# A change to a kernel

A Trainium2 kernel in raw Bass. Each change is traced through the code before it is run; then its result is given, and at the end why.

## The inputs

From the reference program:

~~~python
D_MODEL = 1024
BATCH = 1
SEQ = 512
DEPTH = 1
D_CONV = D_MODEL
CONV_K = 3
HEAD_DIM = 64
N_HEADS = D_MODEL // HEAD_DIM
N_KV_HEADS = 4
GROUP = N_HEADS // N_KV_HEADS
D_ATTN = N_HEADS * HEAD_DIM
D_KV = N_KV_HEADS * HEAD_DIM
WINDOW = 128
BLOCK = 128
ROPE_THETA = 10000.0
D_FF = 2816
N_MOD = 9
EPS = 1e-6
ADA_INIT = 0.5
NEG_INF = -1e30
IN_SPLITS = [D_CONV, D_CONV, D_CONV, D_ATTN, D_KV, D_KV, D_MODEL, D_MODEL]
IN_OFFSETS = [int(o) for o in np.cumsum(IN_SPLITS)[:-1]]
D_IN = int(sum(IN_SPLITS))
MIX_WIDTH = D_MODEL
NSA_WIDTH = MIX_WIDTH // 2
NSA_HEAD_DIM = 64
NSA_HEADS = NSA_WIDTH // NSA_HEAD_DIM
NSA_KV_HEADS = 2
NSA_GROUP = NSA_HEADS // NSA_KV_HEADS
NSA_KV_WIDTH = NSA_KV_HEADS * NSA_HEAD_DIM
CMP_STRIDE = 16
CMP_BLOCK = 2 * CMP_STRIDE
CMP_HIDDEN = 4 * NSA_HEAD_DIM
SEL_BLOCK = 64
N_SELECT = 16
WINDOW_2 = 512
Q_BLOCK = 128
FORCED_SCORE = 1.0e4
MLSTM_WIDTH = MIX_WIDTH - NSA_WIDTH
MLSTM_HEADS = 4
MLSTM_V_DIM = MLSTM_WIDTH // MLSTM_HEADS
def setup_inputs(seed=0):
    out = dict(first_inputs(seed))
    for name, value in second_inputs(seed + 1).items():
        if name != "x":
            out[name + "_2"] = value
    return out
def setup_inputs(seed=0):
    import zlib
    import numpy as np
    out = dict(_drawn_inputs(seed))
    spreads = {}
    factors = {'g_ffn1': 4.738,
     'sinks': 8.0,
     'g_ffn2': 4.909,
     'cmp_pos_k_2': 52.788,
     'cmp_pos_v_2': 7.582,
     'conv_b_2': 6.631,
     'mlstm_norm_2': 3.897,
     'mix_norm_post_2': 3.607,
     'xattn_norm_pre_2': 4.443,
     'mem_norm_2': 2.742,
     'xattn_norm_post_2': 13.285,
     'ffn_norm_pre_2': 11.202,
     'ffn_norm_post_2': 22.535}
    for name, (base, spread) in spreads.items():
        noise = np.random.default_rng([zlib.crc32(name.encode()), seed]).standard_normal(out[name].shape)
        drawn = base * np.exp(spread * noise) if base else spread * noise
        out[name] = __import__('jax').numpy.asarray(drawn.astype(out[name].dtype))
    for name, factor in factors.items():
        out[name] = (out[name] * factor).astype(out[name].dtype)
    return out
~~~

## The kernel

This version passes the check below. Parts that the changes do not touch are left out, as marked.

~~~python
from contextlib import ExitStack
import numpy as np
import concourse.bass as bass
from concourse import mybir
F32 = mybir.dt.float32
F32R = mybir.dt.float32r
ALU = mybir.AluOpType
ACT = mybir.ActivationFunctionType
AX = mybir.AxisListType.X
P = 128
S = 512
D = 1024
DT = D // P
NT = S // P
FF = 2816
FT = FF // P
MEM = 256
HD = 64
# ... lines 19 to 27 left out
AT, NB = {}, 0
for _name, _n in SECTIONS:
    AT[_name] = NB
# ... lines 31 to 33 left out
ADA_BLOCKS = 9 * DT // 2
ADA_FIRST = 8
# ... lines 36 to 41 left out
def used(b):
    return b + START + 1 - (4 if not isinstance(b, int) else sum(c <= b for c in CMP))
# ... lines 44 to 51 left out
CONSTS = (("ident", 128), ("rot", 128), ("swap", 128), ("tri", 512), ("cos", 512), ("sin", 512),
# ... lines 53 to 57 left out
NDIST = S + P
class Joined:
    def __init__(self, first, second):
        self.first, self.second = first, second
    def __getitem__(self, at):
        rows, t, cut = at
        return (self.first if t < NT else self.second)[rows, t, cut]
class Steps:
    def __init__(self, sem, names):
        self.sem, self.names, self.given = sem, names, 0
        assert len(set(names)) == len(names)
    def one(self, name):
        assert self.names[self.given] == name, (name, self.names[self.given])
        self.given += 1
        return 1
    def at(self, name):
        return self.names.index(name) + 1
def build(nc, ten):
    ctx = ExitStack()
    with ctx:
        def sem(name):
            return ctx.enter_context(nc.semaphore(name))
        def alloc(stack, name, shape, dt=F32):
            return stack.enter_context(nc.sbuf_tensor(name, shape, dt))
# ... lines 82 to 87 stand in the diff
        halfnorm = sb("halfnorm", [P, 4])
        c_act = sb("c_act", [P, DT])
# ... lines 90 to 94 left out
        with ExitStack() as s:
            t_hi3 = alloc(s, "t_hi3", [P, 3, 4, 256], F32R)
        x = sb("x", [P, DT, S])
        with ExitStack() as s:
            ada_slots = [alloc(s, f"ada_slot{b}", [P, 2, D]) for b in range(4)]
        with ExitStack() as s:
            tail_gain, tail_sq = alloc(s, "tail_gain", [P, DT, S]), alloc(s, "tail_sq", [P, 4, S])
        with ExitStack() as s:
# ... lines 103 to 109 left out
        with ExitStack() as s:
# ... lines 111 to 114 left out
        with ExitStack() as s:
# ... lines 116 to 119 left out
        with ExitStack() as s:
# ... lines 121 to 124 left out
        with ExitStack() as s:
            alloc(s, "consts_hole", [P, KAT["tri"]])
            s_lo31 = alloc(s, "s_lo31", [P, 3, 4, P], F32R)
# ... lines 128 to 133 stand in the diff
        ps = ctx.enter_context(nc.psum_tensor("ps", [P, 8, S], F32))
        nmx = [sb(f"nmx{k}", [P, 2]) for k in range(3)]
# ... lines 136 to 138 left out
        with ExitStack() as s:
# ... lines 140 to 143 left out
        with ExitStack() as s:
            hid_hi, hid_lo = alloc(s, "hid_hi", [P, 8, S], F32R), alloc(s, "hid_lo", [P, 8, S], F32R)
            y = alloc(s, "y", [P, DT, S])
            with ExitStack() as t:
# ... lines 148 to 151 left out
            with ExitStack() as t:
# ... lines 153 to 162 left out
            with ExitStack() as t:
# ... lines 164 to 171 left out
                with ExitStack() as r:
                    pt1 = [alloc(r, f"pt1_{k}", [P, 2, 256]) for k in range(2)]
                    sc1 = [alloc(r, f"sc1_{k}", [P, 2, 272]) for k in range(3)]
# ... lines 175 to 199 left out
        with ExitStack() as s:
# ... lines 201 to 219 left out
            mo = alloc(s, "mo", [P, 4, S])
            with ExitStack() as t:
                pt2 = [alloc(t, f"pt2_{k}", [P, 2, S]) for k in range(2)]
# ... lines 223 to 227 left out
                sc2 = [normed_pair, act32, square_pair]
# ... lines 229 to 237 left out
        with ExitStack() as s:
# ... lines 239 to 245 left out
            with ExitStack() as t:
                sc3 = [*(alloc(t, f"sc3_{k}", [P, 2, 256]) for k in range(2)), normed2[0]]
                pt3 = [alloc(t, "pt3", [P, 2, 256]), normed2[1]]
        ada_slots += ada_raw
        assert len(ada_slots) == ADA_FIRST
        scratch = nc.dram_tensor("bias_rows", (8, P, NDIST), F32, kind="Internal").ap()
        def col(name, i=0, n=1):
            return cols[:, CAT[name] + i:CAT[name] + i + n]
        def const(name, n=None):
            width = dict(CONSTS)[name] if n is None else n
# ... lines 256 to 269 left out
        block_done, block_used = sem("block_done"), sem("block_used")
# ... lines 271 to 296 left out
        scores_ready, biased, sink_set = sem("scores_ready"), sem("biased"), sem("sink_set")
        exp_done, probs_ready, turned = sem("exp_done"), sem("probs_ready"), sem("turned")
        pt_ready, pv_done = sem("pt_ready"), sem("pv_done")
        out_hi, out_lo = sem("out_hi"), sem("out_lo")
# ... lines 301 to 309 left out
        ca = Steps(sem("cmp_act"), ["gsig", "gT", "kvs", "hi0", "hi1", "hidden0", "mq", "hidden1",
# ... lines 311 to 332 left out
        items = [("local", j, n, 0) for j in range(8) for n in range(NT)]
        L1 = len(items)
        items += [("sparse", j, n, br) for j in range(4) for n in range(NT) for br in range(3)]
        L2 = len(items)
        items += [("cross", h, pair, 0) for h in range(4) for pair in range(2)]
        L3 = len(items)
        def nkeys(g):
            ph, j, n, br = items[g]
            if ph == "local":
                return 128 if n == 0 else 256
            if ph == "sparse":
# ... lines 344 to 358 stand in the diff
                return [(j, sums_bank(g))] if n == NT - 1 else []
            if ph == "sparse":
                return [(j, sums_bank(g))] if (n, br) == (NT - 1, 2) else []
            return [(2 * j + e, sums_bank(g) + e) for e in range(2)] if n == 1 else []
        outs_before = [sum(len(out_tiles(i)) for i in range(g)) for g in range(L3 + 1)]
        def fill_half(r):
            return r // 8, (r // 4) % 2, r % 4
        def fill_parts(g):
            ph, j, n, br = items[g]
            if ph == "local":
                return [g]
            r = 8 * j + 2 * n + br + 1
            return [r] if br and r < 32 else []
        def first_parts(g0):
            return range(2) if items[g0][0] == "sparse" else range(0)
        def hid_base(ffn, third):
            return ffn * FT + 8 * third + (8 if ffn else 0)
# ... lines 376 to 386 stand in the diff
        def nth(b):
            return SEVEN.index(b)
        def quad(k, row, column):
            bank = (2 * k, 2 * k + 1, 4 + 2 * k, 5 + 2 * k)[row]
            return ps[:, bank, HALF * column:HALF * column + HALF]
        def quad_row(k, row):
            bank = (2 * k, 2 * k + 1, 4 + 2 * k, 5 + 2 * k)[row]
            return ps[:, bank, :].rearrange("p (a n) -> p a n", a=2)
# ... lines 395 to 420 left out
        def _(sp):
# ... lines 422 to 462 left out
            late = (ADA_BLOCKS - ADA_FIRST) // 2
# ... lines 464 to 490 left out
        def _(pe):
# ... lines 492 to 515 left out
            def seven_products(p, k, idx, offset):
# ... lines 517 to 519 left out
                early, late = token_half(0), token_half(1)
                gate, up = slice(0, P), slice(P, 2 * P)
                w, s2, ahi, alo = (w_hi[k], w_lo[k]), (s_hi[k], s_lo[k]), act_hi, act_lo
                def product(out, left, right):
                    for t in range(4):
                        lh, ll = left(0, t), left(1, t)
                        rh, rl = right(0, t), right(1, t)
                        mm(out, lh, rh, t == 0, False)
                        mm(out, lh, rl, False, False)
                        last = mm(out, ll, rh, False, t == 3)
                    return last
# ... lines 531 to 548 left out
                product(quad(k, 0, 1), weight(0, up), tokens(0, late)).then_inc(block_done, 1)
            def last_block(b, hi, lo, tiles=DT, offset=0, begin=None):
                k = b % 2
                pe.wait_ge(split_lo, b + 1)
                pe.wait_ge(block_used, used(b) - START)
# ... lines 554 to 697 left out
            def token_tail(b, tiles):
# ... lines 699 to 723 left out
                for k in range(2):
                    pe.wait_ge(split_lo, b + k + 1)
                    pe.wait_ge(block_used, used(b + k) - START)
# ... lines 727 to 747 left out
            def ffn(idx, b0, act_base, offset=0, begin=None, paired=False, tail=False):
# ... lines 749 to 752 left out
                for third, n in enumerate(THIRDS):
                    s = (b0 + 12 * third) // 2
                    for first, end in gu_loops(n, ada):
# ... lines 756 to 770 left out
                        if g is not None:
# ... lines 772 to 784 left out
                            last_block(2 * s + 3, hid_hi, hid_lo, tiles=n, begin=begin)
                    g = next(groups, None)
# ... lines 787 to 793 stand in the diff
                    if c == 0 and u == 0:
                        pe.wait_ge(split_lo, b + 1)
                        if m:
                            pe.wait_ge(block_used, used(b - 1))
                    if c == 0 and u == 1:
                        pe.wait_ge(half_used, halves[0])
                    if AT["mv"] <= b < AT["mv"] + 2:
# ... lines 801 to 824 stand in the diff
                    for a in range(2):
                        out = scores_of(g, a)
                        half = slice(64 * a, 64 * a + 64)
                        cut = slice(n * P, n * P + P)
                        if ph == "local":
                            k0 = P * (n - 1) if n else 0
                            last = mm3(out, hid_hi[half, j, cut], hid_lo[half, j, cut],
                                       k1_hi[half, j // 4, k0:k0 + nk], k1_lo[half, j // 4, k0:k0 + nk])
                        elif ph == "sparse" and br == 0:
                            mm(out, nq_hi[half, j, cut].bitcast(F32), kcmp[half, 0:nk], True, False)
                            last = mm(out, nq_lo[half, j, cut].bitcast(F32), kcmp[half, 0:nk], False,
                                      True)
                        elif ph == "sparse":
                            last = mm3(out, nq_hi[half, j, cut], nq_lo[half, j, cut],
                                       kk_hi[half, br - 1, 0:nk], kk_lo[half, br - 1, 0:nk])
                        else:
                            i = 2 * n + a
                            cut = slice(i * P, i * P + P)
                            for e in range(2):
                                t = 2 * j + e
                                last = mm3(out, qx_hi[:, t, cut], qx_lo[:, t, cut], mn_hi[:, t, :],
                                           mn_lo[:, t, :], e == 0, e == 1)
# ... lines 847 to 854 stand in the diff
                                                       sc(g)[:, a, k:k + w], ident)
                    last.then_inc(turned, 1)
                def product(g):
                    ph, j, n, br = items[g]
                    pe.wait_ge(pt_ready, g + 1)
                    if ph == "cross":
                        if n == 0 and j >= 2:
                            pe.wait_ge(out_lo, outs_before[g] - 2)
                        for a in range(2):
                            m = (2 * n + a) * P
                            for e in range(2):
                                for i in range(2):
                                    f = j * 256 + e * P
                                    last = mm(ps[:, sums_bank(g) + e, m:m + P], vx[:, i, f:f + P],
                                              pt(g)[:, a, i * P:i * P + P], i == 0, i == 1)
                        last.then_inc(pv_done, 1)
# ... lines 871 to 878 stand in the diff
                            out = ps[64 * a:64 * a + 64, sums_bank(g), n * P:n * P + P]
                            if ph == "local":
                                f = (j // 4) * P + 64 * a
                                v = v1[:, (n - 1 if n else 0) + i, f:f + 64]
                                start, stop = i == 0, i == len(tiles) - 1
                            elif br == 0:
                                v = vcmp[0:w, 64 * a:64 * a + 64]
                                start, stop = True, False
                            else:
                                f = (br - 1) * P + 64 * a
                                v = vv[:, i, f:f + 64]
                                start, stop = False, br == 2 and i == len(tiles) - 1
# ... lines 891 to 918 stand in the diff
            for k in range(START):
# ... lines 920 to 923 left out
            for pair in range(4):
# ... lines 925 to 927 left out
                for first, end in ((0, S), (S, NDIST)):
                    for u in range(2):
                        rows = slice(64 * u, 64 * u + 33)
                        last = mm(ps[:, k + 2 * u + first // S, 0:end - first],
                                  relb[rows, 2 * pair + u, :], selector[rows, first:end])
# ... lines 933 to 974 left out
            pe.wait_ge(out_lo, outs_before[L1])
# ... lines 976 to 986 left out
            pe.wait_ge(block_used, used(AT["misc"]) - START)
# ... lines 988 to 992 left out
            def shift_forget():
                pe.wait_ge(block_used, used(AT["misc"]))
                mm(ps[0:P - FROW, 6, :], ident[:, FROW:P], irow[:]).then_inc(mp.sem, mp.one("shift"))
            block_tm(AT["vv"] // 2, 0, act_hi, act_lo, between=shift_forget)
            wait(ca, "gsig")
# ... lines 998 to 1001 left out
            pe.wait_ge(block_used, used(AT["kvc"]))
# ... lines 1003 to 1024 left out
            wait(ca, "kvs")
# ... lines 1026 to 1028 left out
            def query_piece(first, end):
                b = AT["nqb"]
                if first == 0:
                    pe.wait_ge(split_lo, b + 1)
                    pe.wait_ge(block_used, used(AT["mq"]))
# ... lines 1034 to 1043 left out
            wait(ca, "hidden1")
            wait(ca, "gT")
# ... lines 1046 to 1051 left out
            wait(ca, "hiddenT")
# ... lines 1053 to 1065 left out
            pe.wait_ge(block_used, used(AT["mk"]))
            def score(c):
                h, kb, e = mlstm_item(c)
                half = slice(64 * e, 64 * e + 64)
                mm(ps[:, SCORE_BANKS[c % 4], 0:S - kb * P], mqk[half, 2 + h // 2, kb * P:kb * P + P],
                   mqk[half, h // 2, kb * P:S]).then_inc(mp.sem, mp.one(f"scores{c}"))
            def maximum(h, bank):
                row = slice(32 * h, 32 * h + 1)
                mm(ps[:, bank, :], ones[row, :], frow[row, :]).then_inc(mp.sem, mp.one(f"max{h}"))
# ... lines 1075 to 1078 left out
            def mlstm_begin(i):
                if i == 0:
                    wait(md, "run")
                    pe.wait_ge(block_used, used(AT["mv"] + 1))
                    maximum(0, 7)
                if i == 1:
                    pe.wait_ge(biased, L2 - 1)
# ... lines 1086 to 1091 left out
            pe.wait_ge(pt_ready, L2)
            score(2)
            score(3)
            pe.wait_ge(out_lo, outs_before[L2])
# ... lines 1096 to 1125 left out
            def piece(b, first, end):
                k = b % 2
                if first == 0:
                    pe.wait_ge(split_lo, b + 1)
                    pe.wait_ge(block_used, used(b) - START)
# ... lines 1131 to 1202 left out
        def _(act):
            norms = [0]
            count = {"normed": 0, "half": 0}
            def fn(out, in_, func=ACT.Copy, **kw):
                return nc.scalar.activation(out, in_, func, **kw)
# ... lines 1208 to 1235 left out
            def take_root(blocks=NT):
                act.wait_ge(ms_ready, norms[0])
                fn(root[:, 0:blocks], ps[:, 4, 0:blocks], ACT.Sqrt, bias=eps[:, 0:1],
                   scale=1.0 / D).then_inc(root_ready, 1)
            def prenorm(shift=None, first=0, end=DT, after=None, full=None):
                for t in range(first, end):
# ... lines 1242 to 1248 left out
                    else:
                        fn(act_hi[:, t, :], gained[t % 4], ACT.Identity,
                           bias=shift[:, t:t + 1]).then_inc(act32_ready, 1)
            def prenorm_full(shift):
                def keep(t):
                    fn(act_full[:, t, :], gained[t % 4], ACT.Identity,
                       bias=shift[:, t:t + 1]).then_inc(full_ready, 1)
                for t in range(DT):
                    act.wait_ge(normed_ready, count["normed"] + 1)
                    count["normed"] += 1
                    fn(act_hi[:, t, :], gained[t % 4], ACT.Identity,
                       bias=shift[:, t:t + 1]).then_inc(act32_ready, 1)
# ... lines 1261 to 1263 left out
            def ffn_seven(idx, b0, source):
                t_hi, t_raw, t1_raw = t_high_of[idx], t_raw_of[idx], t1_raw_of[idx]
                s_hi, turn = s_high_of[idx], int(idx == 2)
# ... lines 1267 to 1293 left out
                for third, n in enumerate(THIRDS):
                    b = b0 + 12 * third
                    for j in range(n):
# ... lines 1297 to 1303 left out
                        act.wait_ge(block_used, used(b))
# ... lines 1305 to 1321 left out
            def gained_squares(t, source, name="g_final", use=0):
                scale = col(name, t)
                if t == 0:
                    fn(gsum[:], source, ACT.Square, scale=scale).then_inc(gsq_ready, 1)
                elif t < DT - 2:
                    if t >= 3:
                        act.wait_ge(gsum_step, 5 * use + t - 2)
                    fn(gsquare[t % 2][:], source, ACT.Square, scale=scale).then_inc(gsq_ready, 1)
            def token_tail(b0, tiles):
                def gain_y(m, h=None):
                    cut = slice(0, S) if h is None else token_half(h)
                    fn(tail_gain[:, m, cut], y[:, m, cut],
                       scale=col("fpost", m)).then_inc(tail_gained, 1)
# ... lines 1335 to 1338 left out
                def half_root(h):
                    act.wait_ge(ms_ready, norms[0] + h)
                    fn(root[:, 2 * h:2 * h + 2], ps[:, 4, 2 * h:2 * h + 2], ACT.Sqrt, bias=eps[:, 0:1],
                       scale=1.0 / D).then_inc(root_ready, 1)
                act.wait_ge(block_used, used(b0))
# ... lines 1344 to 1352 left out
                act.wait_ge(block_used, used(b0 + 1))
# ... lines 1354 to 1375 left out
            def ffn(b0, source, gained=False, second_split=False, tail=False):
                for third, n in enumerate(THIRDS):
# ... lines 1378 to 1394 left out
                    elif tail:
# ... lines 1396 to 1398 left out
            def residual_squares(b0, source, gained=False, prepared=False):
                for q in range(4):
# ... lines 1401 to 1407 left out
                    act.wait_ge(block_used, used(b))
                    for t in (2 * q, 2 * q + 1):
                        if t != 6:
                            squares(t, source[:, t, :])
                        if gained is True:
                            gained_squares(t, source[:, t, :])
# ... lines 1414 to 1433 stand in the diff
                    target = {"local": hid_hi, "sparse": nq_hi, "cross": act_hi}[items[g][0]]
                    for t, bank in out_tiles(g):
                        act.wait_ge(pv_done, g + 1)
                        fn(target[:, t, :], ps[:, bank, :]).then_inc(out_hi, 1)
                def hi_quarter(r):
                    m, quarter = divmod(r, 8)
                    if quarter < 4:
                        p, k = divmod(fill + m + 1, 2)
                        if quarter == 0:
                            act.wait_ge(raw_in[k], 16 * (p + 1))
                            act.wait_ge(block_done, 2 * p + k + 1)
                        cut = slice(2 * quarter, 2 * quarter + 2)
                        last = fn(w_hi[k][:, cut, :], raw[k][:, cut, :])
# ... lines 1447 to 1468 stand in the diff
            act.wait_ge(cols_in, 16)
            fn(c_act[:], col("c", 0, DT), ACT.Silu).then_inc(c_ready, 1)
            def bias_rows(pair):
                act.wait_ge(brow_sum, pair + 1)
                for u in range(2):
                    k = 4 * (pair % 2) + 2 * u
                    fn(biasrow[2 * pair + u][:], ps[:, k:k + 2, :].rearrange("p a n -> p (a n)")[:, 0:NDIST],
                       scale=-1.0).then_inc(brow_copied, 1)
# ... lines 1477 to 1522 left out
            for r in range(5):
# ... lines 1524 to 1526 left out
                if r == 0:
                    act.wait_ge(block_used, used(b - 1))
                if r >= 2:
                    act.wait_ge(rot_sum, r - 1)
                fn(unrot[b % 2][:], ps[:, 2 * (b % 2):2 * (b % 2) + 2, :],
                   scale=-HD ** -0.5 if r < 4 else 1.0).then_inc(unrot_ready, 1)
# ... lines 1533 to 1539 left out
            act.wait_ge(block_used, used(AT["attnproj"] - 1))
# ... lines 1541 to 1554 left out
            fn(root[:], twosum[:], ACT.Sqrt, scale=1.0 / D).then_inc(root_ready, 1)
# ... lines 1556 to 1559 left out
            act.wait_ge(block_used, used(AT["misc"]))
            fn(gsig[:], irow[:], ACT.Sigmoid).then_inc(ca.sem, ca.one("gsig"))
# ... lines 1562 to 1564 left out
            fn(square[0], square[1], ACT.Ln, bias=ones[:, 0:1]).then_inc(ma.sem, ma.one("ln"))
            hi_next(AT["kk"])
            wait(cp, "gateT")
            fn(gT[:], ps[:, 6, :].rearrange("p (i n) -> p i n", n=P)).then_inc(ca.sem, ca.one("gT"))
            wait(cp, "swap")
            fn(kvs[:], ps[:, 4:6, :]).then_inc(ca.sem, ca.one("kvs"))
# ... lines 1571 to 1578 left out
            fn(cb_hi[0][:], cb[:]).then_inc(ca.sem, ca.one("hi0"))
            act.wait_ge(block_done, done(AT["nqa"]))
            fn(nq_hi[:, 0:2, :], ps[:, 0:2, :], scale=-HD ** -0.5).then_inc(qk_hi, 1)
            hi_next(AT["mq"])
            wait(cd, "cb1")
            fn(cb_hi[1][:], cb[:]).then_inc(ca.sem, ca.one("hi1"))
            def hidden(e):
                act.wait_ge(block_done, done(CMP[2 * e + 1]))
                fn(hc[0:62, e, :], ps[0:62, 4 + e, 0:256], ACT.Silu) \
                    .then_inc(ca.sem, ca.one(f"hidden{e}"))
            def convolved(e, name):
                wait(cd, f"conv{e}")
                for u in range(2):
                    last = fn(mqk[:, 2 * e + u, :], usum[:, u, :], ACT.Silu,
                              bias=col("conv2b", 2 * e + u))
                last.then_inc(ca.sem, ca.one(name))
# ... lines 1595 to 1604 left out
            rows = scratch.rearrange("h p n -> h (p n)")[:, P - 1:P - 1 + P * (NDIST - 1)]
# ... lines 1606 to 1608 left out
            fn(hcT.rearrange("p e i n -> p (e i) n"),
               ps[:, 6, 0:256].rearrange("p (a n) -> p a n", n=64)[:, :, 0:62]) \
                .then_inc(ca.sem, ca.one("hiddenT"))
            convolved(1, "mk")
            act.wait_ge(block_done, done(AT["nqb"]))
            fn(nq_hi[:, 2:4, :], ps[:, 2:4, :], scale=-HD ** -0.5).then_inc(qk_hi, 1)
            def negated(h, bank):
                wait(mp, f"max{h}")
                fn(nmax[h][:], ps[:, bank, :], scale=-1.0).then_inc(ma.sem, ma.one(f"nmax{h}"))
# ... lines 1618 to 1632 left out
            def mlstm_begin(i):
# ... lines 1634 to 1636 left out
                if i == 1:
                    negated(1, 7)
                    act.wait_ge(biased, L2)
# ... lines 1640 to 1677 left out
            act.wait_ge(block_used, used(AT["out2"]))
            squares(0, y[:, 0, :])
            squares(1, y[:, 1, :])
            for q in (1, 2):
                hi_next(AT["out2"] + q + 1)
                act.wait_ge(block_used, used(AT["out2"] + q))
# ... lines 1684 to 1773 left out
        def _(dve):
# ... lines 1775 to 2097 left out
            def ffn_seven(idx, b0, gate):
# ... lines 2099 to 2101 left out
                turn, sums = int(idx == 2), 4 * idx - 4
# ... lines 2103 to 2136 left out
                def add_products(b):
# ... lines 2138 to 2140 left out
                    early, late = gu[k][:, :, token_half(0)], gu[k][:, :, token_half(1)]
# ... lines 2142 to 2149 left out
                def activation_sums():
                    early, late = token_half(0), token_half(1)
# ... lines 2152 to 2165 left out
                def product(b):
                    k = b % 2
                    count["silu"] += 1
                    dve.wait_ge(silu_ready, count["silu"])
                    up = gu[k][:, 0, :] if b in SEVEN else ps[:, 2 * k + 1, :]
                    v.tensor_tensor(gu[k][:, 0, :], gu[k][:, 1, :], up, ALU.mult).then_inc(block_used, 1)
# ... lines 2172 to 2181 left out
                for third, n in enumerate(THIRDS):
                    b = b0 + 12 * third
                    for j in range(n):
# ... lines 2185 to 2188 left out
                        if (third, j) == (0, 3):
                            dve.wait_ge(t_high, sums + 4)
                            late = token_half(1)
                            v.tensor_tensor(act_lo[:, 0:4, late], t1_raw[:],
                                            act_hi[:, 0:4, late].bitcast(F32), ALU.subtract).then_inc(t_low, 1)
# ... lines 2194 to 2196 left out
                        if (third, j) == (0, turn):
# ... lines 2198 to 2211 left out
                    elif idx == 2:
# ... lines 2213 to 2215 left out
            def attention(g0, g1, fill=None, take_half=None, ahead=None):
                def bias(g):
# ... lines 2218 to 2225 stand in the diff
                            add = const("mask")[:, 256 - nk:256]
                            least = negsink[:, 2 * j + a:2 * j + a + 1]
                        elif ph == "sparse":
                            first = P * (NT - 1 - n)
                            row = table[:, j + 4 * a, :]
                            add = row[:, first + 31:S:16] if br == 0 else row[:, first:S]
                        else:
                            add = zeros[:, 0:nk]
                        last = v.tensor_tensor_reduce(sc(g)[:, a, 0:nk],
                                                      scores_of(g, a), add, 1.0, least,
                                                      ALU.add, ALU.min, nmx[g % 3][:, a:a + 1])
                    last.then_inc(biased, 1)
                def norm(g):
                    ph, j, n, br = items[g]
                    dve.wait_ge(exp_done, g + 1)
                    w = inv[g % 3]
                    link(v.reciprocal(w[:], den[g % 3][:]))
                    if ph == "sparse" and n == 0 and br == 0:
                        link(v.tensor_scalar(w[:], w[:], const("valid"), None, ALU.mult))
                    nk = nkeys(g)
                    for a in range(2):
                        gate = None
                        if ph == "sparse":
                            at = 1 + 3 * j + br + 12 * a
                            gate = gT[:, n, at:at + 1]
                        last = v.tensor_scalar(sc(g)[:, a, 0:nk], sc(g)[:, a, 0:nk], w[:, a:a + 1],
                                               gate, ALU.mult, *([ALU.mult] if gate is not None else []))
                    last.then_inc(probs_ready, 1)
                def outs(g):
                    hi_to, lo_to = {"local": (hid_hi, hid_lo), "sparse": (nq_hi, nq_lo),
                                    "cross": (act_hi, act_lo)}[items[g][0]]
                    for i, (t, bank) in enumerate(out_tiles(g)):
                        dve.wait_ge(out_hi, outs_before[g] + i + 1)
                        v.tensor_tensor(lo_to[:, t, :], ps[:, bank, :], hi_to[:, t, :].bitcast(F32),
                                        ALU.subtract).then_inc(out_lo, 1)
                def fill_step(r):
                    m, u, c = fill_half(r)
                    if u == 1 and c < 2:
                        p, k = divmod(fill + m + 1, 2)
                        if c == 0:
                            dve.wait_ge(split_hi, 2 * p + k + 1)
                        cut = slice(4 * c, 4 * c + 4)
                        last = v.tensor_tensor(w_lo[k][:, cut, :], raw[k][:, cut, :],
                                               w_hi[k][:, cut, :].bitcast(F32), ALU.subtract)
                        if c == 1:
                            last.then_inc(split_lo, 1)
                    if c == 3:
                        if u == 0:
                            count["half"] += 1
                            dve.wait_ge(half_done, count["half"])
                            take_half(2 * m).then_inc(half_used, 1)
# ... lines 2277 to 2299 stand in the diff
            v.memset(eps[:], EPS).then_inc(filled, 1)
            dve.wait_ge(filled, 1)
# ... lines 2302 to 2304 left out
            for h in range(8):
                rows = slice(64 * (h % 2), 64 * (h % 2) + 33)
                last = v.tensor_scalar(relb[rows, h, :], ones[rows, :], rel[rows, h:h + 1], None,
# ... lines 2308 to 2345 left out
            for i in range(4):
                for u in range(2):
# ... lines 2348 to 2352 left out
                    dve.wait_ge(block_used, used(b))
# ... lines 2354 to 2365 left out
                dve.wait_ge(block_used, used(b))
# ... lines 2367 to 2394 left out
            for r in range(5):
# ... lines 2396 to 2407 left out
                dve.wait_ge(block_used, used(b))
# ... lines 2409 to 2423 left out
            for q in range(4):
# ... lines 2425 to 2431 left out
                dve.wait_ge(block_used, used(b))
# ... lines 2433 to 2496 left out
            wait(ca, "gsig")
# ... lines 2498 to 2508 left out
            def blocks_of(e):
                if e == 0:
                    wait(ca, "kvs")
# ... lines 2512 to 2804 left out
    rows, n = w.shape
# ... lines 2806 to 2811 left out
        blocks.append(np.concatenate([tiles(w) for w in parts], axis=2))
# ... lines 2813 to 2816 left out
        first = 0
# ... lines 2818 to 2830 left out
    rows = heads_to_rows(local_head, 16)
# ... lines 2832 to 2840 left out
    nq, kc, vc, ks, vs, kw, vw, gt, mq, mk, mv, mi, mf, mo = cut(
        a["w_in_2"][0], [512] + [128] * 6 + [24, 256, 256, 512, 4, 4, 512])
# ... lines 2843 to 2850 left out
    rows = heads_to_rows(sparse_head, 8)
# ... lines 2852 to 2870 left out
        part = np.asarray(vec).reshape(-1, P).T
# ... lines 2872 to 2945 left out
~~~

## The check

Each version is built for the chip and then run in the instruction-level simulator with its race detector on. The run must end, and the outputs must be finite and agree with the reference within bounds. A version can fail by a data race, a semaphore race, a deadlock, NaN or inf, wrong values, a read of memory that it has not written, or a refusal by the build. The simulator fills memory that was never written with NaN and refuses most reads of bytes that still belong to an earlier tile.

## Change 1, to the kernel above

~~~diff
--- before.py
+++ after.py
@@ -82,6 +82,8 @@
         def sb(name, shape, dt=F32):
             return alloc(ctx, name, shape, dt)
         cols = sb("cols", [P, NCOL])
+        with ExitStack() as s:
+            sc0 = [alloc(s, "sc0_0", [P, 2, 32])]
         mods = sb("mods", [P, 72])
         gains = sb("gains", [P, 5, DT])
         negsink = sb("negsink", [P, 16])
@@ -128,6 +130,9 @@
         consts = sb("consts", [P, NCONST])
         zeros = sb("zeros", [P, 256])
         ones = sb("ones", [P, P])
+        with ExitStack() as s:
+            pt0 = alloc(s, "pt0", [P, 2, P])
+            sc0.append(alloc(s, "sc0_1", [P, 2, 32]))
         w2 = sb("w2", [P, 2, 2, HD])
         quarter_sum = sb("quarter_sum", [P, 32])
         ada_part = [sb(f"ada_part{k}", [P, 32]) for k in range(2)]
@@ -344,15 +349,21 @@
                 return 8 * n + 7 if br == 0 else 128 * (n + 1)
             return MEM
         def sc(g):
-            return {"local": sc1, "sparse": sc2, "cross": sc3}[items[g][0]][g % 3]
+            ph, j, n, br = items[g]
+            if ph == "sparse":
+                return sc2[(2 * (NT * j + n) + br - 1) % 3] if br else sc0[n % 2]
+            return {"local": sc1, "cross": sc3}[ph][g % 3]
         def pt(g):
-            return {"local": pt1, "sparse": pt2, "cross": pt3}[items[g][0]][g % 2]
+            ph, j, n, br = items[g]
+            if ph == "sparse":
+                return pt2[br - 1] if br else pt0
+            return {"local": pt1, "cross": pt3}[ph][g % 2]
         def key_tiles(g):
             n = nkeys(g)
             return [(k, min(128, n - k)) for k in range(0, n, 128)]
         def sums_bank(g):
             ph, j, n, br = items[g]
-            return 6 if j % 2 == 0 or ph == "sparse" else {"local": 5, "cross": 2}[ph]
+            return 2 if ph == "cross" and j % 2 else 6
         def out_tiles(g):
             ph, j, n, br = items[g]
             if ph == "local":
@@ -376,11 +387,19 @@
         def scores_of(g, a):
             if items[g][0] == "cross":
                 return ps[:, g % 2, 256 * a:256 * a + MEM]
+            if items[g][0] == "sparse":
+                return ps[:, (4, 0, 2)[items[g][3]] + a, 0:nkeys(g)]
             return ps[:, 2 * (g % 2) + a, 0:nkeys(g)]
+        TURNED = ((0, P, 2 * P), (0, 2 * P, 0), (3 * P, 0, 0), (0, 0, 0))
+        TURNS_AFTER = ((), ((2, 1),), ((2, 1),), ((1, 0), (2, 1)))
+        TURNED_WITH = ((2, 1, 0), (1, 0, 0), (1, 0, 0), (0, 0, 0))
         def turned_to(g, rows, width):
-            if items[g][0] == "sparse":
-                return ps[0:rows, 4:6, 0:width]
-            return ps[0:rows, 4, :].rearrange("p (a n) -> p a n", a=2)[:, :, 0:width]
+            ph, j, n, br = items[g]
+            if ph == "sparse":
+                first = TURNED[n][br]
+                return ps[0:rows, 4:6, first:first + width]
+            bank = 4 + g % 2 if items[g][0] == "local" else 4
+            return ps[0:rows, bank, :].rearrange("p (a n) -> p a n", a=2)[:, :, 0:width]
         HALF = S // 2
         SEVEN = [AT[name] + 12 * third + j for name in ("ffn2", "ffn3") for third, n in enumerate(THIRDS)
                  for j in range(4 if third == 0 else 0, n)]
@@ -787,7 +806,7 @@
                     if g is not None:
                         ada_folded_columns(g)
             def attention(g0, g1, fill=None, behind=None, ahead=None):
-                def part(r):
+                def part(r, sides=(0, 1)):
                     m, u, c = fill_half(r)
                     b = fill + m
                     k = b % 2
@@ -801,24 +820,25 @@
                         i = 2 * u + c // 2
                         cut = slice(i * P, i * P + P)
                         out = ps[:, 7, 256 * (c // 2):256 * (c // 2) + 256]
-                        for t in range(4 * (c % 2), 4 * (c % 2) + 4):
+                        for t in [4 * (c % 2) + 2 * e + f for e in sides for f in range(2)]:
                             mm(out, act_hi[:, t, cut], w_hi[k][:, t, :], t == 0, False)
                             mm(out, act_lo[:, t, cut], w_hi[k][:, t, :], False, False)
                             last = mm(out, act_hi[:, t, cut], w_lo[k][:, t, :], False, t == DT - 1)
                     else:
                         cut = slice(u * P, u * P + P)
                         out = ps[:, 7, :]
-                        for t in (2 * c, 2 * c + 1):
+                        for t in [2 * c + e for e in sides]:
                             mm(out, w_hi[k][:, t, cut], act_hi[:, t, :], t == 0, False)
                             mm(out, w_hi[k][:, t, cut], act_lo[:, t, :], False, False)
                             last = mm(out, w_lo[k][:, t, cut], act_hi[:, t, :], False, t == DT - 1)
-                    if c == 3:
+                    if c == 3 and 1 in sides:
                         last.then_inc(block_done if u else half_done, 1)
                         halves[0] += 1 - u
                 def scores(g):
                     ph, j, n, br = items[g]
-                    if g - g0 >= 2:
-                        pe.wait_ge(biased, g - 1)
+                    back = 3 if ph == "sparse" else 2
+                    if g - g0 >= back:
+                        pe.wait_ge(biased, g - back + 1)
                     nk = nkeys(g)
                     if ph == "cross" and n == 0:
                         pe.wait_ge(block_used, used(AT["xq"] + j))
@@ -847,8 +867,16 @@
                     last.then_inc(scores_ready, 1)
                 def turn(g):
                     pe.wait_ge(probs_ready, g + 1)
-                    if g > g0:
-                        pe.wait_ge(pt_ready, g)
+                    ph, j, n, br = items[g]
+                    before = {"local": 2, "sparse": 3, "cross": 1}[ph]
+                    if g - g0 >= before:
+                        pe.wait_ge(pt_ready, g - before + 1)
+                    if ph == "sparse":
+                        if br == 0 and g + 3 < g1:
+                            pe.wait_ge(biased, g + 4)
+                        for later, earlier in TURNS_AFTER[n]:
+                            if br == later:
+                                pe.wait_ge(pt_ready, g - later + earlier + 1)
                     for a in range(2):
                         for k, w in key_tiles(g):
                             last = nc.tensor.transpose(turned_to(g, w, k + P)[:, a, k:],
@@ -871,8 +899,8 @@
                         return
                     if n == 0 and br == 0 and ph == "sparse":
                         pe.wait_ge(out_lo, outs_before[g])
-                    elif n == 0 and br == 0 and j >= 2:
-                        pe.wait_ge(out_lo, outs_before[g] - 1)
+                    elif n == 0 and br == 0 and j >= 1:
+                        pe.wait_ge(out_lo, outs_before[g])
                     tiles = key_tiles(g)
                     for i, (k, w) in enumerate(tiles):
                         for a in range(2):
@@ -891,28 +919,64 @@
                             last = mm(out, v, pt(g)[0:w, a, k:k + P], start, stop)
                     last.then_inc(pv_done, 1)
                 scores(g0)
-                for r in first_parts(g0):
-                    part(r)
-                if items[g0][0] == "sparse":
-                    pe.wait_ge(block_used, used(AT["nqb"]))
                 if items[g0][0] == "local":
                     pe.wait_ge(block_used, used(AT["v"]))
+                    scores(g0 + 1)
+                    for g in range(g0, g1, 2):
+                        if g + 2 < g1:
+                            scores(g + 2)
+                            scores(g + 3)
+                        part(g)
+                        turn(g)
+                        turn(g + 1)
+                        part(g + 1)
+                        product(g)
+                        product(g + 1)
+                    return
+                if items[g0][0] == "sparse":
+                    scores(g0 + 1)
+                    for r in first_parts(g0):
+                        part(r)
+                    pe.wait_ge(block_used, used(AT["nqb"]))
+                    scores(g0 + 2)
+                    def fill_side(g, sides):
+                        for r in fill_parts(g):
+                            part(r, sides)
+                    for a in range(g0, g1, 3):
+                        b, c, n = a + 1, a + 2, items[a][2]
+                        if a + 3 < g1:
+                            scores(a + 3)
+                            scores(b + 3)
+                            scores(c + 3)
+                        fill_side(b, (0, 1))
+                        turn(a)
+                        if a + 3 == g1:
+                            ahead(0)
+                        if n == NT - 1:
+                            fill_side(c, (0,))
+                        turn(b)
+                        if a + 3 == g1:
+                            ahead(1)
+                        if n in (1, 2):
+                            fill_side(c, (0,))
+                        if n == NT - 1:
+                            fill_side(c, (1,))
+                        turn(c)
+                        if n == 0:
+                            fill_side(c, (0,))
+                        if n < NT - 1:
+                            fill_side(c, (1,))
+                        for g in (a, b, c):
+                            product(g)
+                    return
                 scores(g0 + 1)
                 scores(g0 + 2)
                 for g in range(g0, g1):
                     if g + 3 < g1:
                         scores(g + 3)
-                    parts = fill_parts(g) if fill is not None else []
-                    for r in parts:
-                        part(r)
-                    if parts:
-                        turn(g)
                     if g > g0:
                         product(g - 1)
-                    if not parts:
-                        turn(g)
-                    if ahead is not None and g >= g1 - 3:
-                        ahead(g - g1 + 3)
+                    turn(g)
                     if behind is not None and g >= g1 - 2:
                         behind(g - g1 + 2, 0, 4)
                 product(g1 - 1)
@@ -1414,20 +1478,23 @@
                         elif gained:
                             gained_squares(t, source[:, t, :], gained, 1)
             def attention(g0, g1, fill=None, ahead=None):
-                def exps(g):
+                def exps(g, heads=(0, 1)):
                     act.wait_ge(biased, g + 1)
                     nk = nkeys(g)
                     if items[g][0] == "local":
                         act.wait_ge(sink_set, g + 1)
                         nk += 1
-                    for a in range(2):
+                    for a in heads:
                         last = fn(sc(g)[:, a, 0:nk], sc(g)[:, a, 0:nk], ACT.Exp, scale=-1.0,
                                   bias=nmx[g % 3][:, a:a + 1], accum_out=den[g % 3][:, a:a + 1])
-                    last.then_inc(exp_done, 1)
+                    if 1 in heads:
+                        last.then_inc(exp_done, 1)
                 def copy(g):
-                    act.wait_ge(turned, g + 1)
-                    if g - g0 >= 2:
-                        act.wait_ge(pv_done, g - 1)
+                    ph, j, n, br = items[g]
+                    act.wait_ge(turned, g + 1 + (TURNED_WITH[n][br] if ph == "sparse" else 0))
+                    back = 3 if items[g][0] == "sparse" else 2
+                    if g - g0 >= back:
+                        act.wait_ge(pv_done, g - back + 1)
                     rows, width = min(nkeys(g), P), P * len(key_tiles(g))
                     fn(pt(g)[0:rows, :, 0:width], turned_to(g, rows, width)).then_inc(pt_ready, 1)
                 def outs(g):
@@ -1447,22 +1514,60 @@
                         if quarter == 3:
                             last.then_inc(split_hi, 1)
                 exps(g0)
-                for r in first_parts(g0):
-                    hi_quarter(r)
+                if items[g0][0] == "local":
+                    exps(g0 + 1)
+                    for g in range(g0, g1, 2):
+                        if g > g0:
+                            outs(g - 1)
+                        hi_quarter(g)
+                        hi_quarter(g + 1)
+                        if g + 2 < g1:
+                            exps(g + 2)
+                        copy(g)
+                        copy(g + 1)
+                        if g + 2 < g1:
+                            exps(g + 3)
+                    outs(g1 - 1)
+                    return
+                if items[g0][0] == "sparse":
+                    exps(g0 + 1)
+                    for r in first_parts(g0):
+                        hi_quarter(r)
+                    exps(g0 + 2)
+                    for a in range(g0, g1, 3):
+                        b, c, following = a + 1, a + 2, a + 3 < g1
+                        for r in fill_parts(b):
+                            hi_quarter(r)
+                        if following:
+                            exps(a + 3)
+                            exps(b + 3)
+                        copy(a)
+                        if not following:
+                            ahead(0)
+                        copy(b)
+                        if not following:
+                            ahead(1)
+                        apart = following and items[a][2] == NT - 1
+                        if apart:
+                            exps(c + 3, (0,))
+                        copy(c)
+                        if following:
+                            exps(c + 3, (1,) if apart else (0, 1))
+                        else:
+                            ahead(2)
+                        for r in fill_parts(c):
+                            hi_quarter(r)
+                        outs(c)
+                        if items[a] == ("sparse", 2, 3, 0):
+                            act.wait_ge(block_used, used(AT["mo"] + 1))
+                            fn(mo[:], mo[:], ACT.Tanh, scale=0.5).then_inc(ca.sem, ca.one("mo"))
+                    return
                 for g in range(g0, g1):
                     if g + 1 < g1:
                         exps(g + 1)
                     copy(g)
                     if g > g0:
                         outs(g - 1)
-                    if fill is not None:
-                        for r in fill_parts(g):
-                            hi_quarter(r)
-                    if items[g] == ("sparse", 2, 3, 0):
-                        act.wait_ge(block_used, used(AT["mo"] + 1))
-                        fn(mo[:], mo[:], ACT.Tanh, scale=0.5).then_inc(ca.sem, ca.one("mo"))
-                    if ahead is not None and g >= g1 - 3:
-                        ahead(g - g1 + 3)
                 outs(g1 - 1)
             act.dma_start(cols[:], ten["cols"]).then_inc(cols_in, 16)
             act.dma_start(selector[0:33, :], ten["selector"]).then_inc(sel_in, 16)
@@ -2218,8 +2323,9 @@
                     ph, j, n, br = items[g]
                     nk = nkeys(g)
                     dve.wait_ge(scores_ready, g + 1)
-                    if g - g0 >= 3:
-                        dve.wait_ge(turned, g - 2)
+                    back = (6, 5, 4)[br] if ph == "sparse" else 3
+                    if g - g0 >= back:
+                        dve.wait_ge(turned, g - back + 1)
                     for a in range(2):
                         least = 3e38
                         if ph == "local":
@@ -2277,23 +2383,57 @@
                         else:
                             dve.wait_ge(block_done, done(fill + m))
                             take_half(2 * m + 1).then_inc(block_used, 1)
-                late = 1 if items[g0][0] == "sparse" else 2
                 bias(g0)
                 bias(g0 + 1)
                 norm(g0)
+                if items[g0][0] == "sparse":
+                    bias(g0 + 2)
+                    norm(g0 + 1)
+                    for a in range(g0, g1, 3):
+                        b, c, following = a + 1, a + 2, a + 3 < g1
+                        if following:
+                            bias(a + 3)
+                        norm(c)
+                        if a > g0:
+                            outs(a - 1)
+                        if following:
+                            bias(b + 3)
+                            norm(a + 3)
+                            norm(b + 3)
+                        for r in fill_parts(b):
+                            fill_step(r)
+                        if following:
+                            bias(c + 3)
+                        for r in fill_parts(c):
+                            fill_step(r)
+                    ahead(1)
+                    ahead(2)
+                    outs(g1 - 1)
+                    return
+                if items[g0][0] == "local":
+                    norm(g0 + 1)
+                    for g in range(g0, g1, 2):
+                        if g + 2 < g1:
+                            bias(g + 2)
+                        if g > g0:
+                            outs(g - 1)
+                        fill_step(g)
+                        if g + 2 < g1:
+                            bias(g + 3)
+                            norm(g + 2)
+                        fill_step(g + 1)
+                        if g + 2 < g1:
+                            norm(g + 3)
+                    outs(g1 - 1)
+                    return
                 for g in range(g0, g1):
                     if g + 2 < g1:
                         bias(g + 2)
                     if g + 1 < g1:
                         norm(g + 1)
-                    if g >= g0 + late:
-                        outs(g - late)
-                    if fill is not None:
-                        for r in fill_parts(g):
-                            fill_step(r)
-                    if ahead is not None and g >= g1 - 2:
-                        ahead(g - g1 + 3)
-                for g in range(g1 - late, g1):
+                    if g >= g0 + 2:
+                        outs(g - 2)
+                for g in range(g1 - 2, g1):
                     outs(g)
             v.memset(ones[:], 1.0)
             v.memset(zeros[:], 0.0)
~~~

### Trace

1. Hunks in order.
- SBUF: `sc0_0` (2x32 fp32, 256 B) overlays `mods`; `pt0` (1024 B) overlays `w2`; `sc0_1` (256 B) overlays `quarter_sum` and `ada_part0`.
- `sc`, `pt`, `sums_bank`: sparse buffers go per branch; local sums always use bank 6.
- `scores_of`, `turned_to`: sparse scores use banks 4/5, 0/1, 2/3; turned data uses column windows of 4:6; local turns alternate banks 4/5.
- PE `part`, `scores`, `turn`, `product`: sides, new wait counts.
- PE driver: separate local and sparse loops; `ahead(2)` is not called.
- ACT: split `exps`, new `copy` waits, new loops, `mo` moved.
- DVE: `bias` waits `(6, 5, 4)`, new loops.

2. Overlays. `mods` is 72 x 4 = 288 B, covering `sc0_0`; `w2` is 2x2x64x4 = 1024 B, equal to `pt0`; 128 + 128 B cover `sc0_1`. Sizes fit without growth. Who still reads the old tiles? `pt0` is first written by `copy(32)`, after `turned` from PE. The last readers of `mods`, `w2`, `quarter_sum` are left out; their names belong to modulation and compression, stages that feed the scores. No printed line reads them in sparse attention.

3. Sparse `sc`. With q = 4j+n, b uses `sc2[2q%3]`, c uses `sc2[(2q+1)%3]`. For q=0: b 0, c 1; q=1: b 2, c 0; q=2: b 1, c 2. So c of q+1 (g=3q+5) reuses b of q (3q+1), distance 4; b of q+2 reuses c of q, distance 5; `sc0` repeats at distance 6. `back = (6, 5, 4)[br]` with `turned, g - back + 1` requires exactly those transposes. A branch 0 row is at most 8*3+7 = 31 columns, inside 32.

4. Does the longer `back` expose `nmx[g % 3]` and `den[g % 3]`, still three deep? `bias(g)` must follow `exps(g-3)`. On DVE, prologue: bias 32, 33, norm 32, bias 34, norm 33. Loop a=32: bias 35 (norm 32 done), norm 34, bias 36 (norm 33 done), norm 35, 36, bias 37 (norm 34 done). Each `norm` waits `exp_done, g + 1`, so `nmx` has been read. `exps(g)` waits `biased`, issued after that `norm`, whose `reciprocal(w[:], den...)` is linked. Both close.

5. Banks 4/5 in sparse. PSUM forbids two engines in one bank and quadrant at once, disjoint columns included, as the Trainium skill states under PSUM bank collisions, so columns alone do not protect.
- n=0: `TURNED_WITH` (2,1,0): `copy(a)` waits until all three are turned. No PE write overlaps.
- n=1, 2: `copy(a)` waits for b; `turn(c)` waits `pt_ready, g - 2 + 1 + 1`, count c, hence the copy of b.
- n=3: each turn waits for the preceding copy.
- Next branch 0 scores: `scores(a+3)` is issued after the products of the previous group, each behind `pt_ready, g + 1`. DVE reads them before `turn(a)`, which waits `biased, g + 4`.
Widths: n=1 b uses 256..512, n=2 a 384..512, c 0..384, n=3 0..512. No conflict remains.

6. Score banks 0..3: `scores(b+3)` waits `biased` for b, `scores(c+3)` for c (`back = 3`). For the first trip, `scores(33)` precedes the nqb wait, but writes banks 0/1; nqb lies in `ps[:, 2:4, :]`, and `scores(34)` for 2/3 follows the wait. `scores(32)` takes 4/5: `hidden1` is waited for on PE earlier; the lines giving any later use are omitted.

7. Sparse `pt`: one buffer per branch, reused at distance 3. `copy` waits `pv_done, g - 2`, meaning item g-3 finished. Bank 6: branch 0 starts, branches 1 and 2 add to the same columns; the next n's start clears bits only of finished columns. At n=0 the wait on `out_lo, outs_before[g]` protects the previous head.

8. Deadlock, sparse trip a=35 (n=1). PE `scores(38..40)` need biased 36, 37, 38, that is items 35, 36, 37: all issued by DVE in the previous trip, item 37 last, behind turned item 33. DVE `bias(38)` needs only its scores and turned item 32. PE `turn(35)` then runs. DVE `norm(37)` needs `exps(37)`, at the end of the previous ACT trip. `bias(39)` needs turned item 34. ACT `exps(38)`, `exps(39)`, `copy(35)` follow. `bias(40)` needs turned 36, for which PE needs only DVE work issued before `bias(40)`. `turn(37)` needs `copy(36)`, before `exps(40)` on ACT. No cycle.

9. Trip n=3, a=41: `apart` places `exps(46,(0,))` before `copy(43)`; `bias(46)` needs turned 42, and `turn(42)` needs `copy(41)`, earlier on ACT. `exp_done` increments only with head 1, after `copy(43)`. Closed by `if 1 in heads`.

10. Fill. Odd r (8j+3, 5, 7, 9) are split by sides; even ones run whole. The waits under `c == 0` lie only in even r, so none is doubled. Tile order is 2c, 2c+1; the start at t=0 and increment at side 1 each occur once. `half_used` for r=8j+4 comes from `fill_step(8j+3)` a trip earlier; `split_hi` from `hi_quarter(8j+3)`, too. At n=3 of j=3, r is 32, 33, refused by `r < 32`.

11. Local. Trip g: `bias(g+2)` needs turned g-1, `bias(g+3)` turned g, which PE issues without needing them. ACT `exps(g+3)` follows both copies; `norm(g+3)` is last on DVE. `turn(g)` waits for the copy of g-2 from the same bank, 4 + g%2. At j>=1, n=0, `product(g)` waits for out_lo = j; DVE does `outs(g-1)` after `bias(g+2)`, whose scores PE has already issued. Last trip g=30: all `g + 2 < g1` work is skipped and `outs(31)` closes j=7. `hi_quarter(g)` at g=8m needs block m-1, finished at `part(g-1)`.

12. End of sparse: items 77, 78, 79. Does `mlstm_begin(1)` still fit? Its `biased, L2 - 1` covers item 78, whose banks were 0/1 by parity and are 0/1 by branch now. Later scores wait `pt_ready, L2`, so 4/5 are copied. ACT runs `copy(77)`, ahead(0), `copy(78)`, ahead(1), so `turn(79)` gets its count. The PE loop no longer calls `ahead(2)`; the printed PE function has branches for 0 and 1, with the rest left out. A hidden branch for 2 cannot be assumed.

13. `mo` moves after `outs(c)` of group (2,3); its wait is on an earlier fill block. Cross keeps product-before-turn, one-deep turning and DVE outs two behind. Their counts equal the old ones.

14. No printed line gives a failure. The riskiest accesses are the shared banks 4/5, closed by `TURNED_WITH`, `TURNS_AFTER` and `biased, g + 4`; the remaining doubts are the overlaid tiles' last readers and the omitted `ahead(2)` body. The forecast is that the version passes.

Verdict before the run: it passes the check (chance of passing: 77 in 100).

### Result

The version passed the check. It also gave the right result on a Trainium2 chip.

## Why change 1 passed

A near version failed with a data race:

~~~text
PsumBankConflict: PSUM bank conflict (core 0): Activation READ(ps) and the earlier PE WRITE(ps) both use PSUM bank 4, partitions 0-31, and nothing orders them: the earlier instruction is PE instruction #6867 and engine Activation is only synchronized with PE instructions through #6864.
Prior Instruction I-5159 :  PE Matmult wait:S[probs_ready]>=35 out=[dt.float32@ps_set+2304:[[4096, 128], [1, 128]]] in=[dt.float32@consts_set:[[2305, 128], [1, 128]], dt.float32@act32_set:[[1024, 128], [1, 128]]] start_tensor_calc=True stop_tensor_calc=True is_transpose=True tile_size=(128, 128) tile_position=(0, 0) 
[cut]
~~~

From that version to this one:

~~~diff
--- before.py
+++ after.py
@@ -392,5 +392,6 @@
             return ps[:, 2 * (g % 2) + a, 0:nkeys(g)]
         TURNED = ((0, P, 2 * P), (0, 2 * P, 0), (3 * P, 0, 0), (0, 0, 0))
-        TURNS_AFTER = ((), ((2, 0),), ((2, 1),), ((1, 0), (2, 1)))
+        TURNS_AFTER = ((), ((2, 1),), ((2, 1),), ((1, 0), (2, 1)))
+        TURNED_WITH = ((2, 1, 0), (1, 0, 0), (1, 0, 0), (0, 0, 0))
         def turned_to(g, rows, width):
             ph, j, n, br = items[g]
@@ -1490,5 +1491,6 @@
                         last.then_inc(exp_done, 1)
                 def copy(g):
-                    act.wait_ge(turned, g + 1)
+                    ph, j, n, br = items[g]
+                    act.wait_ge(turned, g + 1 + (TURNED_WITH[n][br] if ph == "sparse" else 0))
                     back = 3 if items[g][0] == "sparse" else 2
                     if g - g0 >= back:
~~~

PSUM banks 4 and 5 hold the turned data of all three branches of a sparse group. `TURNED` gives the branches column windows, but the Trainium skill's PSUM page states that two engines may not access one bank and quadrant together, even at disjoint columns. That rule decides the case, and the message reports a breach of it.

In the near version, `copy` waited only `act.wait_ge(turned, g + 1)`, and `TURNS_AFTER[0]` is empty. The prior instruction writes at `ps+2304`, which is bank 4, column 256, under `probs_ready` 35: item 34, the third branch at n = 0, whose window is 2 * P. Activation was synchronised only through #6864. With two transposes per item, that is likely the end of `turn(32)`, so the reader is likely `copy(32)`.

Here `TURNED_WITH[0]` is (2, 1, 0), so each copy at n = 0 waits until all three branches are turned. At n = 1 and 2, `copy(a)` waits for b as well, and `TURNS_AFTER` pair (2, 1) holds `turn(c)` until b is copied. The near version's (2, 0) at n = 1 waited only for a's copy. At n = 3 the pairs (1, 0) and (2, 1) alternate turn and copy. The next group's branch 0 scores in the same banks are issued before this group's turns and after the previous group's products, which wait `pt_ready`; `turn(a)` then waits `biased, g + 4`, so DVE has read them.

The trace in hindsight. Step 5 decided it: it refused to trust columns and closed each n with `TURNED_WITH` or `TURNS_AFTER`; the recounted waits hold. Step 10 is false in "Tile order is 2c, 2c+1": that is only the `else` path; the other path takes four tiles, `4 * (c % 2) + 2 * e + f`. Distances 4, 5 and 6 in step 3 and the waits of steps 8 and 9 recount correctly.

Steps 2 and 12 rested on left-out lines: the last readers of the overlaid tiles, and the body of PE `ahead`. Step 13's "earlier fill block" was also a guess. The simulator pass settles the overlay and `ahead(2)` doubts for that check; the chip result was right as well.

To carry over. When several transposes share a PSUM bank in separate columns, check for each copy that no later write to that bank can run beside it: either the copy waits for that write, or the write waits for the copy.
